# A change to a kernel

A Trainium2 kernel in raw Bass. Each change is traced through the code before it is run; then its result is given, and at the end why.

## The inputs

From the reference program:

~~~python
D_MODEL = 1024
BATCH = 1
SEQ = 1024
DEPTH = 1
DEC_BATCH = 8
DEC_SEQ = 16
PAST_LEN = 256
CHUNK = 64
MIX_WIDTH = D_MODEL
M_HEADS = 4
R_HEADS = 4
M_WIDTH = MIX_WIDTH // 2
R_WIDTH = MIX_WIDTH - M_WIDTH
M_DH = M_WIDTH // M_HEADS
R_DH = R_WIDTH // R_HEADS
IN_WIDTH = 4 * M_WIDTH + 2 * M_HEADS + 4 * R_WIDTH
I_OFF = 4 * M_WIDTH
F_OFF = I_OFF + M_HEADS
ROPE_BASE = 10000.0
PEER_HEADS = 8
PEER_NKEYS = 128
PEER_NEXP = PEER_NKEYS * PEER_NKEYS
PEER_DQ = 256
PEER_TOPK = 16
PEER_BLOCK = 128
LN_EPS = 1e-5
HEAD_EPS = 1e-6
ALPHA = (2.0 * DEPTH) ** 0.25
BETA = (8.0 * DEPTH) ** -0.25
kernel_name = "hymba_mlstm_retention_peer_stream_step"
F32 = jnp.float32
_drawn_inputs = setup_inputs
def setup_inputs(seed: int = 0) -> dict:
    key = jax.random.key(seed)
    ks = jax.random.split(key, 24)
    nrm = lambda k, shp, s: jax.random.normal(k, shp, F32) * s
    D = D_MODEL
    b_in = nrm(ks[10], (DEPTH, IN_WIDTH), 0.02)
    b_in = b_in.at[:, F_OFF:F_OFF + M_HEADS].add(jnp.linspace(3.0, 6.0, M_HEADS))
    w_in = nrm(ks[9], (DEPTH, D, IN_WIDTH), D ** -0.5)
    vcols = jnp.zeros((IN_WIDTH,), F32).at[2 * M_WIDTH:3 * M_WIDTH].set(1.0)
    vcols = vcols.at[F_OFF + M_HEADS + 2 * R_WIDTH:F_OFF + M_HEADS + 3 * R_WIDTH].set(1.0)
    w_in = w_in * (1.0 + (BETA - 1.0) * vcols)
    return {
        "x_prompt": nrm(ks[0], (BATCH, SEQ, D), 1.0),
        "x_sample": nrm(ks[1], (DEC_BATCH, DEC_SEQ, D), 1.0),
        "c_prompt": nrm(ks[2], (BATCH, D), 1.0),
        "c_sample": nrm(ks[3], (DEC_BATCH, D), 1.0),
        "state_mlstm_C": nrm(ks[4], (DEPTH, DEC_BATCH, M_HEADS, M_DH, M_DH), 0.1),
        "state_mlstm_n": nrm(ks[5], (DEPTH, DEC_BATCH, M_HEADS, M_DH), 0.5),
        "state_mlstm_m": nrm(ks[6], (DEPTH, DEC_BATCH, M_HEADS), 0.5),
        "state_ret_S": nrm(ks[7], (DEPTH, DEC_BATCH, R_HEADS, R_DH, R_DH), 0.1),
        "w_ada": nrm(ks[8], (DEPTH, D, 6 * D), D ** -0.5),
        "b_ada": nrm(ks[11], (DEPTH, 6 * D), 0.02),
        "w_in": w_in,
        "b_in": b_in,
        "head_g": 1.0 + nrm(ks[12], (DEPTH, MIX_WIDTH), 0.02),
        "w_out": nrm(ks[13], (DEPTH, MIX_WIDTH, D), BETA * MIX_WIDTH ** -0.5),
        "ln1_g": 1.0 + nrm(ks[14], (DEPTH, D), 0.02),
        "ln1_b": nrm(ks[15], (DEPTH, D), 0.02),
        "w_pq": nrm(ks[16], (DEPTH, D, PEER_HEADS * PEER_DQ), D ** -0.5),
        "sub_keys": nrm(ks[17], (DEPTH, 2, PEER_NKEYS, PEER_DQ // 2), (PEER_DQ // 2) ** -0.5),
        "expert_u": nrm(ks[18], (DEPTH, PEER_NEXP, D), D ** -0.5),
        "expert_v": nrm(ks[19], (DEPTH, PEER_NEXP, D), BETA * PEER_HEADS ** -0.5),
        "ln2_g": 1.0 + nrm(ks[20], (DEPTH, D), 0.02),
        "ln2_b": nrm(ks[21], (DEPTH, D), 0.02),
    }
def setup_inputs(seed=0):
    import zlib
    import numpy as np
    out = dict(_drawn_inputs(seed))
    spreads = {}
    factors = {'head_g': 63.976, 'ln2_g': 24.513, 'ln2_b': 23.392}
    for name, (base, spread) in spreads.items():
        noise = np.random.default_rng([zlib.crc32(name.encode()), seed]).standard_normal(out[name].shape)
        drawn = base * np.exp(spread * noise) if base else spread * noise
        out[name] = __import__('jax').numpy.asarray(drawn.astype(out[name].dtype))
    for name, factor in factors.items():
        out[name] = (out[name] * factor).astype(out[name].dtype)
    return out
~~~

## The kernel

This version passes the check below. Parts that the changes do not touch are left out, as marked.

~~~python
from contextlib import ExitStack
import concourse.bass as bass
from concourse import mybir
F32 = mybir.dt.float32
U32 = mybir.dt.uint32
F32R = mybir.dt.float32r
ALU = mybir.AluOpType
ACT = mybir.ActivationFunctionType
AX = mybir.AxisListType.X
P = 128
D = 1024
KC = D // P
SEQ, SEQS, SLEN = 1024, 8, 16
NP = SEQ // P
NB = NP + 1
SB = NB - 1
# ... lines 17 to 25 left out
ALPHA = 2.0 ** 0.25
# ... lines 27 to 35 left out
HC = 2 * PH
# ... lines 37 to 78 left out
    ds = [np.where(lows.T, np.exp(lg[h] * np.maximum(diff, 0)), 0) for h in range(H)]
# ... lines 80 to 86 left out
class Order:
    def __init__(self, eng):
        self.eng, self.sem = eng, OWN[eng.engine]
        self.restart()
    def link(self, ins):
        self.n += 1
        ins.then_inc(self.sem, 1)
        self.eng.wait_ge(self.sem, self.n)
    def restart(self):
        self.eng.sem_clear(self.sem)
        self.n = 0
def alone(eng):
    eng.sem_inc(TICK[eng.engine], 1)
TICK, OWN = {}, {}
def build(nc, a, o):
    with ExitStack() as top:
        def sem(name):
            return top.enter_context(nc.semaphore(name))
        def dram(name, shape):
            return nc.dram_tensor(name, shape, F32).ap()
        for eng in (nc.scalar, nc.vector, nc.gpsimd):
            TICK[eng.engine] = sem(f"tick_{len(TICK)}")
        for eng in (nc.vector, nc.gpsimd):
            OWN[eng.engine] = sem(f"order_{len(OWN)}")
        mod_d = dram("mod_d", [9, 6 * D])
        x1_d = dram("x1_d", [NTOK, D])
# ... lines 113 to 125 left out
        with ExitStack() as late:
            def keep(name, shape, dt=F32):
                return late.enter_context(nc.sbuf_tensor(name, shape, dt))
            experts, gates = keep("experts", [P, NG + 1, SLOTS], U32), keep("gates", [P, NG, SLOTS])
            with nc.sbuf_tensor("h2T", [P, KC, TD + P], F32) as h2T:
# ... lines 131 to 133 left out
            acc = keep("acc", [P, NB, D])
# ... lines 135 to 138 left out
def load_mod_rows(eng, dst, mod_d, part, b, done):
    cols = slice(part * D, (part + 1) * D)
    if b < NP:
        eng.dma_start(dst, mod_d[0, cols].partition_broadcast(P)).then_inc(done, 16 * SEQS)
    else:
        for s in range(SEQS):
            eng.dma_start(dst[s * SLEN:(s + 1) * SLEN, :],
                          mod_d[1 + s, cols].partition_broadcast(SLEN)).then_inc(done, 16)
def modulation_phase(nc, a, sem, mod_d, cst, ones, const):
    WCOL = 512
    NCB = 6 * D // WCOL
    NBUF = 3
    ident = const("ident")
    with ExitStack() as ctx:
        def sb(name, shape):
            return ctx.enter_context(nc.sbuf_tensor(name, shape, F32))
# ... lines 155 to 160 left out
        cps = ctx.enter_context(nc.psum_tensor("cps", [P, KC, 9], F32))
        mps = ctx.enter_context(nc.psum_tensor("mod_ps", [9, 2, WCOL], F32))
# ... lines 163 to 205 left out
        def _(pe):
            pe.wait_ge(silu_done, 1)
            pe.wait_ge(in_loaded, 64)
            for k in range(KC):
                mm = pe.transpose(cps[:, k, :], c9[:, k * P:(k + 1) * P], ident[0:9, 0:9])
            mm.then_inc(cT_ps, 1)
            pe.wait_ge(cT_done, 1)
            for c in range(NCB):
# ... lines 214 to 216 left out
                for k in range(KC):
                    mm = pe.matmul(mps[:, c % 2, :], cT[:, k, :], wa[:, c % NBUF, k, :],
                                   start=(k == 0), stop=(k == KC - 1))
                mm.then_inc(prod_done, 1)
def mixer_phase(nc, a, o, sem, mod_d, cst, ones, const, hB, gB):
    _, _, C_p, n_p, m_p, S_p, C_s, n_s, m_s, S_s = o
    ident = const("ident")
    with ExitStack() as ctx:
        def sb(name, shape):
            return ctx.enter_context(nc.sbuf_tensor(name, shape, F32))
        def ps(name, shape):
            return ctx.enter_context(nc.psum_tensor(name, shape, F32))
# ... lines 229 to 234 left out
        G = {n: sb("g_" + n, [P, NB, H]) for n in
# ... lines 236 to 245 left out
        with ExitStack() as c2:
            def sb2(name, shape):
                return c2.enter_context(nc.sbuf_tensor(name, shape, F32))
            NX = 4
            xb = sb2("xb", [P, NX, D])
            sh, sc = sb2("sh", [P, D]), sb2("sc", [P, D])
            st, mv, sd, rs = sb2("st", [P, 2, 2, 6]), sb2("mv", [P, 2, 2]), sb2("sd", [P, 2, 1]), sb2("rs", [P, 2, 1])
            x_in = [sem(f"a_x{i}") for i in range(NX)]
            rows_in = sem("a_rows")
            var_ready, sd_ready, h_ready, hT_ps, hT_done = (sem("a_var"), sem("a_sd"), sem("a_h"), sem("a_hTp"),
# ... lines 256 to 266 left out
            def _(sp):
                for b in range(NB):
# ... lines 269 to 274 left out
                    if b == 1:
                        sp.dma_start(wg[:, :, :], a["w_in"][0, :, GATE0:RET0].rearrange("(k p) n -> p k n", p=P)
                                     ).then_inc(g_in, 16)
                        sp.dma_start(bg[:, :], a["b_in"][0, GATE0:RET0].partition_broadcast(P)).then_inc(g_in, 16)
                        for q in range(SEQS):
                            sp.dma_start(G["mp"][q * SLEN:(q + 1) * SLEN, SB, :],
                                         a["state_mlstm_m"][0, q, :].partition_broadcast(SLEN)).then_inc(g_in, 16)
                sp.dma_start(tab[:, :], a["consts"][:, NKEEP:NCONST]).then_inc(rows_in, 16)
                sp.wait_ge(h_ready, NP)
                sp.wait_ge(rows_in, 16 * (2 * SEQS + 1))
                load_mod_rows(sp, sh[:, :], mod_d, 0, SB, rows_in)
                load_mod_rows(sp, sc[:, :], mod_d, 1, SB, rows_in)
                sp.wait_ge(rows_in, 16 * (4 * SEQS + 1))
            @block.scalar
            def _(act):
                for b in range(NB):
                    act.wait_ge(var_ready, b + 1)
                    act.activation(sd[:, b % 2, :], mv[:, b % 2, 1:2], ACT.Sqrt).then_inc(sd_ready, 1)
# ... lines 293 to 296 left out
            def _(dve):
                own = Order(dve)
                def stats(b):
                    dve.wait_ge(x_in[b % NX], 16 * (b // NX + 1))
                    for i in range(2):
                        ins = dve.bn_stats(st[:, b % 2, i, :], xb[:, b % NX, i * 512:(i + 1) * 512])
                    own.link(ins)
                    own.link(dve.bn_aggr(mv[:, b % 2, :], st[:, b % 2, :, :]))
                    dve.tensor_scalar(mv[:, b % 2, 1:2], mv[:, b % 2, 1:2], LN_EPS, None, ALU.add).then_inc(var_ready, 1)
                stats(0)
                for b in range(NB):
# ... lines 308 to 319 stand in the diff
                    pe.wait_ge(hT_done, b + 1)
                    for k in range(KC):
                        mm = pe.matmul(gps[:, b, :], hT[:, k, b * P:(b + 1) * P], wg[:, k, :],
                                       start=(k == 0), stop=(k == KC - 1))
                    return mm
                for b in range(NB):
                    pe.wait_ge(h_ready, b + 1)
                    if b >= 2:
                        pe.wait_ge(hT_done, b - 1)
                    for k in range(KC):
                        mm = pe.transpose(hold[b % 2][k // 4][:, k % 4, :], xb[:, b % NX, k * P:(k + 1) * P], ident)
                    mm.then_inc(hT_ps, 1)
                    if b == 2:
                        pe.wait_ge(g_in, 16 * (2 + SEQS))
                    if b >= 2:
                        gate_product(b - 2)
                for b in range(NB - 2, NB):
                    mm = gate_product(b)
                mm.then_inc(gate_ps, 1)
        with ExitStack() as c2:
# ... lines 340 to 360 left out
            def _(pe):
# ... lines 362 to 373 left out
                pe.matmul(ends[:, SB, :], const("last", P, P), bR[:, SB, :], start=True, stop=True).then_inc(end_ps, 1)
# ... lines 375 to 378 left out
            def _(act):
# ... lines 380 to 382 left out
                act.activation(g["t"], g["t"], ACT.Ln, bias=1.0).then_inc(ln_ready, 1)
# ... lines 384 to 442 left out
        with ExitStack() as c2:
            def sb2(name, shape):
                return c2.enter_context(nc.sbuf_tensor(name, shape, F32))
# ... lines 446 to 461 left out
            w_in_ = [sem(f"c_w{i}") for i in range(2)]
            cs_in = [sem(f"c_cs{i}") for i in range(2)]
            z_done, z_taken, z_ready = sem("c_z"), sem("c_zt"), sem("c_zr")
# ... lines 465 to 481 left out
            def rounds(eng, body):
                for grp in range(2):
                    with eng.Fori(0, H // 2) as i:
                        body(grp, i)
# ... lines 486 to 492 left out
            def _(sp):
                def body(grp, i):
                    for hh in range(2):
                        head = 4 * grp + 2 * i + hh
                        h = 2 * i + hh
                        sp.wait_ge(z_done, NB * (head + 1))
                        sp.wait_ge(z_taken, NB * (head + 1))
                        for dst, src in weights(hh, grp, h):
                            sp.dma_start(dst, src).then_inc(w_in_[hh], 16)
                        sp.wait_ge(state_free[hh], 2 * grp + i + 1)
                        src = a["state_ret_S"] if grp else a["state_mlstm_C"]
                        sp.dma_start(Cs[:, hh, :, 0:DH],
                                     src[0, :, bass.ds(h, 1), :, :].rearrange("b h d e -> d (b h) e")
                                     ).then_inc(cs_in[hh], 16)
                        if not grp:
                            sp.dma_start(Cs[:, hh, :, DH:VW],
                                     a["state_mlstm_n"][0, :, bass.ds(h, 1), :].rearrange("b h d -> d (b h)").unsqueeze(2),
                                     allow_slow_non_contiguous=True).then_inc(cs_in[hh], 16)
# ... lines 511 to 521 left out
                def body(grp, i):
                    for hh in range(2):
                        n = 36 * grp + 18 * i + NB * hh
                        h = 2 * i + hh
                        oc, on, ocs, ons = (S_p, n_p, S_s, n_s) if grp else (C_p, n_p, C_s, n_s)
                        pool.wait_ge(c_ready, n + NP + 1)
                        alone(pool)
                        pool.dma_start(oc[0, 0, bass.ds(h, 1), :, :].rearrange("h d e -> d (h e)"), C[:, hh, 0:DH]
                                       ).then_inc(stored[hh], 16)
                        if not grp:
                            pool.dma_start(n_p[0, 0, bass.ds(h, 1), :].rearrange("h d -> d h"), C[:, hh, DH:VW],
                                           allow_slow_non_contiguous=True).then_inc(stored[hh], 16)
                        pool.wait_ge(c_ready, n + NB + 1)
                        alone(pool)
                        pool.dma_start(ocs[0, :, bass.ds(h, 1), :, :].rearrange("b h d e -> d (b h) e"),
                                       Cs[:, hh, :, 0:DH]).then_inc(stored[hh], 16)
                        if not grp:
                            pool.dma_start(n_s[0, :, bass.ds(h, 1), :].rearrange("b h d -> d (b h)").unsqueeze(2),
                                           Cs[:, hh, :, DH:VW], allow_slow_non_contiguous=True).then_inc(stored[hh], 16)
                        pool.wait_ge(stored[hh], stores_before(grp, i + 1))
                        pool.sem_inc(state_free[hh], 1)
# ... lines 543 to 596 left out
                def body(grp, i):
                    project(grp, i, 0)
                    for j in range(STEPS):
                        if j + 1 < STEPS:
                            project(grp, i, j + 1)
                        small(grp, i, j)
# ... lines 603 to 606 left out
                def body(grp, i):
                    for j in range(STEPS):
                        n = 36 * grp + 18 * i + j
                        hh, b, pb = j // NB, j % NB, j % 2
                        head = 4 * grp + 2 * i + hh
                        vw = DH if grp else VW
                        act.wait_ge(qk_done, n + 1)
                        if b == SB:
                            for s in range(SEQS):
                                act.activation(qTs[:, s, s * SLEN:(s + 1) * SLEN], qk_ps[:, 0, s * SLEN:(s + 1) * SLEN],
                                               ACT.Copy)
                        act.activation(qT[:, :, :], qk_ps[:, 0:2, :], ACT.Copy).then_inc(qk_copied, 1)
                        if not grp:
                            act.wait_ge(mrow_done, n + 1)
                            alone(act)
                            act.activation(dm[:, :], m_ps[:, 0, :], ACT.Exp,
                                           bias=G["a"][:, b, bass.ds(2 * i + hh, 1)]).then_inc(dm_ready, 1)
                        act.activation(gB[:, b, bass.ds(head * DH, DH)], zc[:, pb, 2 * DH:3 * DH],
                                       ACT.Copy)
                        act.wait_ge(num_done, n + 1)
                        act.wait_ge(c_ready, n + 1)
                        alone(act)
                        scale = (const("interR", H * (b == SB), H)[:, bass.ds(2 * i + hh, 1)] if grp
                                 else G["inter"][:, b, bass.ds(2 * i + hh, 1)])
                        act.activation(xo[:, 0:vw], xo_ps[:, 0:vw], ACT.Copy, scale=scale).then_inc(inter_ready, 1)
                rounds(act, body)
            @block.vector
            def _(dve):
# ... lines 635 to 703 left out
                def body(grp, i):
                    own.restart()
                    for j in range(STEPS):
                        step(grp, i, j)
                rounds(dve, body)
def output_phase(nc, a, sem, mod_d, x1_d, h2_d, const, hB, gB):
    ident = const("ident")
    NH = 2 * H
    with ExitStack() as ctx:
        def sb(name, shape):
            return ctx.enter_context(nc.sbuf_tensor(name, shape, F32))
        wo = sb("wo", [P, KC, D])
        hg, l1g, l1b = sb("hg", [P, D]), sb("l1g", [P, D]), sb("l1b", [P, D])
        g1, sc2, sh2 = sb("g1", [P, D]), sb("sc2", [P, D]), sb("sh2", [P, D])
        xb = sb("xo_x", [P, 2, D])
        y = sb("y", [P, D])
        eps = sb("eps", [P, 2])
        yT = sb("yT", [P, KC, P])
        x1 = sb("x1", [P, 2, D])
        h2 = sb("h2", [P, 2, D])
        st, mv, sd = sb("st3", [P, NH, 6]), sb("mv3", [P, NH, 2]), sb("sd3", [P, NH])
        st2, mv2, sd2 = sb("st32", [P, 2, 6]), sb("mv32", [P, 2]), sb("sd32", [P, 1])
        tps = [ctx.enter_context(nc.psum_tensor(f"t3{i}", [P, 4, P], F32)) for i in range(2)]
        ops = [ctx.enter_context(nc.psum_tensor(f"o3{i}", [P, D], F32)) for i in range(2)]
        w_in_, rows_in, x_in = sem("d_w"), sem("d_rows"), [sem("d_x0"), sem("d_x1")]
# ... lines 729 to 731 left out
        eps_ready, var_ready, sd_ready = sem("d_eps"), sem("d_var"), sem("d_sd")
        x1_ready, h2_ready = sem("d_x1r"), sem("d_h2")
# ... lines 734 to 753 left out
        def _(pool):
# ... lines 755 to 762 left out
            for b in range(NB):
# ... lines 764 to 766 left out
                pool.wait_ge(h2_ready, b + 1)
                pool.dma_start(x1_d[rows, :], x1[:, b % 2, :]).then_inc(stored[b % 2], 16)
# ... lines 769 to 772 left out
        def _(act):
            def root(n, dst, var, which):
                act.wait_ge(var_ready, n)
                act.activation(dst, var, ACT.Sqrt, bias=eps[:, which:which + 1]).then_inc(sd_ready, 1)
# ... lines 777 to 783 left out
            for b in range(NB):
                act.activation(gB[:, b, MW:D], gB[:, b, MW:D], ACT.Silu).then_inc(sig_ready, 1)
            act.wait_ge(eps_ready, 2)
# ... lines 787 to 801 left out
        def _(pe):
            for b in range(NB):
                pe.wait_ge(y_ready, b + 1)
                for k in range(KC):
                    mm = pe.transpose(tps[k // 4][:, k % 4, :], y[:, k * P:(k + 1) * P], ident)
                mm.then_inc(yT_ps, 1)
                pe.wait_ge(yT_done, b + 1)
                if b == 0:
                    pe.wait_ge(w_in_, 64)
                if b >= 2:
                    pe.wait_ge(x1_ready, b - 1)
                for c in range(2):
                    for k in range(KC):
                        mm = pe.matmul(ops[b % 2][:, c * 512:(c + 1) * 512], yT[:, k, :],
                                       wo[:, k, c * 512:(c + 1) * 512], start=(k == 0), stop=(k == KC - 1))
                mm.then_inc(o_done, 1)
        @block.vector
        def _(dve):
            own = Order(dve)
            asked = [0]
            def ask(ins):
                asked[0] += 1
                ins.then_inc(var_ready, 1)
                return asked[0]
            def stats(src):
                for i in range(2):
# ... lines 828 to 837 stand in the diff
                own.link(ins)
                for h in range(NH):
                    ins = dve.bn_aggr(mv[:, h, :], st[:, h, :])
                return ask(ins)
            def heads(n, b):
                dve.wait_ge(sd_ready, n)
                own.link(dve.reciprocal(sd[:, :], sd[:, :]))
                if b >= 1:
                    dve.wait_ge(yT_ps, b)
                for h in range(NH):
                    cols = slice(h * DH, (h + 1) * DH)
                    ins = dve.tensor_scalar(y[:, cols], hB[:, b, cols], mv[:, h, 0:1], sd[:, h:h + 1],
                                            ALU.subtract, ALU.mult)
# ... lines 851 to 856 left out
            for b in range(NB):
                xv, hv = x1[:, b % 2, :], h2[:, b % 2, :]
                if b >= 2:
                    dve.wait_ge(stored[b % 2], 32 * (b // 2))
                dve.wait_ge(rows_in, 16 * (3 if b < NP else 6) * SEQS)
                dve.wait_ge(o_done, b + 1)
                own.link(dve.tensor_tensor(hv, ops[b % 2][:, :], g1[:, :], ALU.mult))
                dve.wait_ge(x_in[b % 2], 16 * (b // 2 + 1))
                ins = dve.scalar_tensor_tensor(hv, xb[:, b % 2, :], ALPHA, hv, ALU.mult, ALU.add)
                ins.then_inc(x1_ready, 1)
                dve.wait_ge(x1_ready, b + 1)
# ... lines 868 to 882 stand in the diff
    QUADS = P // 4
    with ExitStack() as ctx:
        def sb(name, shape, dt=F32):
            return ctx.enter_context(nc.sbuf_tensor(name, shape, dt))
        wq = sb("wq", [P, KC, HC * P])
        keysT = sb("keysT", [P, 2, P])
        h2 = sb("r_h2", [P, D])
        qT = sb("r_qT", [P, HC, P])
        S, S2 = sb("r_S", [P, HC, NK]), sb("r_S2", [P, HC, NK])
# ... lines 892 to 894 left out
        sv, si, sif = sb("sv", [P, HC, TOPK]), sb("si", [P, HC, TOPK], U32), sb("sif", [P, HC, TOPK])
# ... lines 896 to 905 left out
        qps = [ctx.enter_context(nc.psum_tensor(f"q4{i}", [P, 4, P], F32)) for i in range(2)]
        sps = ctx.enter_context(nc.psum_tensor("s4", [P, HC, NK], F32))
        wps = [ctx.enter_context(nc.psum_tensor(f"w4{i}", [P, 4, NK], F32)) for i in range(2)]
        w_in_, keys_in, kT_ps, kT_done = [sem(f"r_w{i}") for i in range(4)], sem("r_keys"), sem("r_kTp"), sem("r_kT")
        blk_in, h2T_ps, h2T_done, q_ps, q_done, s_ps, s_done, s_free = (
# ... lines 911 to 916 left out
            [sem("r_ws0"), sem("r_ws1")])
        block = ctx.enter_context(nc.Block())
        def rounds(eng, body):
            body(0, 1, True, False)
            with eng.Fori(1, ND) as b:
# ... lines 922 to 929 stand in the diff
        def _(sp):
            sp.dma_start(keys, a["sub_keys"][0].rearrange("c n d -> n c d")).then_inc(keys_in, 16)
            sp.dma_start(h2[:, :], h2_d[0:P, :]).then_inc(blk_in, 16)
            for j in range(4):
                cols = slice(4 * j * P, 4 * (j + 1) * P)
                sp.dma_start(wq[:, :, cols], a["w_pq"][0, :, cols].rearrange("(k p) n -> p k n", p=P)
                             ).then_inc(w_in_[j], 16)
            sp.wait_ge(h2T_ps, 1)
            sp.dma_start(h2[:, :], h2_d[P:2 * P, :]).then_inc(blk_in, 16)
            def body(b, slot, dense, table):
                if not (isinstance(b, int) and b + 2 >= NB):
                    sp.wait_ge(h2T_ps, b + 2)
                    sp.dma_start(h2[:, :], h2_d[bass.ds((b + 2) * P, P), :]).then_inc(blk_in, 16)
                if table:
                    for half in range(2):
                        sp.wait_ge(w_done, QUADS * (b - 1) + QUADS // 2 * (half + 1))
                        sp.dma_start(weight_d[:, :, bass.ds((b - 1) * P + half * HP, HP)].rearrange("i j t -> j i t"),
                                     stage[:, half, :, :]).then_inc(w_stored[half], 16)
            rounds(sp, body)
# ... lines 949 to 951 left out
        def _(pe):
            def front(b, slot, q):
                if q == 0:
                    pe.wait_ge(blk_in, 16 * b + 16)
                if q < 2:
                    for k in range(4):
                        at = (4 * q + k) * P
# ... lines 959 to 974 stand in the diff
                    if g == 0:
                        pe.wait_ge(q_done, 4 * b + 4)
                        pe.wait_ge(s_done, b)
                    for hc in range(4 * g, 4 * g + 4):
                        mm = pe.matmul(sps[:, hc, :], qT[:, hc, :], keysT[:, hc % 2, :], start=True, stop=True)
                    if g == 3:
                        mm.then_inc(s_ps, 1)
            pe.wait_ge(keys_in, 16)
            for c in range(2):
                mm = pe.transpose(qps[0][:, c, :], keys[:, c, :], ident)
# ... lines 985 to 992 stand in the diff
                    if table:
                        n = QUADS * (b - 1) + q
                        pe.wait_ge(hotJ_ready, n + 1)
                        pe.wait_ge(hotJ3_ready, n + 1)
                        pe.wait_ge(hotI_ready, n + 1)
                        if q >= 2:
                            pe.wait_ge(w_done, n - 1)
                        for t in range(4):
                            mm = pe.matmul(wps[q % 2][:, t, :], hotJ[:, q % 2, t, :], hotI[:, q % 2, t, :],
                                           start=True, stop=True)
                        mm.then_inc(w_ps, 1)
                    if slot is not None:
                        front(b + 1, slot, q)
                if dense:
                    pe.wait_ge(pick_ready, b + 1)
                    for c in range(3):
                        mm = pe.transpose(qps[0][:, c, :], pick[:, c, :], ident)
                    mm.then_inc(pickT_ps, 1)
                    pe.wait_ge(pickT_done, b + 1)
                    pe.wait_ge(w_done, QUADS * b)
            rounds(pe, body)
        @block.scalar
        def _(act):
            def front(b, slot, q):
                if q == 1:
                    act.wait_ge(h2T_ps, b + 1)
                    alone(act)
# ... lines 1020 to 1028 stand in the diff
                act.wait_ge(s_ps, b + 1)
                act.wait_ge(s_free, b)
                alone(act)
                for i in range(2):
                    cp = act.activation(S[:, 8 * i:8 * i + 8, :], sps[:, 8 * i:8 * i + 8, :], ACT.Copy)
                cp.then_inc(s_done, 1)
            act.wait_ge(kT_ps, 1)
            act.activation(keysT[:, :, :], qps[0][:, 0:2, :], ACT.Copy).then_inc(kT_done, 1)
# ... lines 1037 to 1039 left out
            def scaled(b, q):
                act.wait_ge(hotI_raw, QUADS * (b - 1) + q + 1)
                for t in range(4 * q, 4 * q + 4):
                    hot = hotI[:, q % 2, t % 4, :]
                    ins = act.activation(hot, hot, ACT.Copy, scale=pickT[:, 2, t:t + 1])
                ins.then_inc(hotI_ready, 1)
            def body(b, slot, dense, table):
                for q in range(QUADS):
                    if q == EXP0:
                        act.wait_ge(tv_ready, b + 1)
                        act.activation(gate, gate, ACT.Exp).then_inc(gexp, 1)
                    if table:
                        for nxt in ((0, 1) if q == 0 else (q + 1,)):
                            if nxt < QUADS:
                                scaled(b, nxt)
                        if q % (QUADS // 2) == 0:
                            act.wait_ge(w_stored[q // (QUADS // 2)], 16 * (b - 1))
                            alone(act)
                        act.wait_ge(w_ps, QUADS * (b - 1) + q + 1)
                        at = 4 * q % HP
                        act.activation(stage[:, 4 * q // HP, :, at:at + 4].rearrange("j i t -> j t i"),
                                       wps[q % 2][:, :, :], ACT.Copy).then_inc(w_done, 1)
                    if slot is not None:
                        front(b + 1, slot, q)
                if slot is not None:
                    scores(b + 1)
                if dense:
                    act.wait_ge(pickT_ps, b + 1)
                    act.activation(pickT[:, :, :], qps[0][:, 0:3, :], ACT.Copy).then_inc(pickT_done, 1)
# ... lines 1069 to 1083 left out
        def _(dve):
# ... lines 1085 to 1104 left out
            def body(b, slot, dense, table):
                own.restart()
                quads = iter(range(QUADS))
                def hot(count):
                    for q in range(QUADS):
                        if not table or count == 0:
                            return
                        q = next(quads, None)
                        if q is None:
                            return
                        count -= 1
                        if q == 0:
                            dve.wait_ge(pickT_done, b)
                        if q >= 2:
                            dve.wait_ge(w_ps, QUADS * (b - 1) + q - 1)
                        dve.tensor_scalar(hotJ[:, q % 2, 3, :], iota, pickT[:, 1, 4 * q + 3:4 * q + 4], None,
                                          ALU.is_equal).then_inc(hotJ3_ready, 1)
                        dve.tensor_tensor(hotI[:, q % 2, :, :], iota.unsqueeze(1).broadcast_to([P, 4, NK]),
                                          pickT[:, 0, 4 * q:4 * q + 4].unsqueeze(2).broadcast_to([P, 4, NK]),
                                          ALU.is_equal).then_inc(hotI_raw, 1)
                selections = [0]
                def between():
# ... lines 1127 to 1133 stand in the diff
                dve.tensor_copy(sif[:, :, :], si[:, :, :])
                v = sv[:, :, :].rearrange("p (h c) k -> p h c k", c=2)
                f = sif[:, :, :].rearrange("p (h c) k -> p h c k", c=2)
                shape = [P, PH, TOPK, TOPK]
                for dst, i0, i1, nj in ((cand[:, :, 0:4 * TOPK], 0, 4, TOPK), (cand[:, :, 4 * TOPK:NC], 4, TOPK, 4)):
                    part_shape = [P, PH, i1 - i0, nj]
                    ins = dve.tensor_tensor(dst.rearrange("p h (i j) -> p h i j", j=nj),
                                            v[:, :, 0, i0:i1].unsqueeze(3).broadcast_to(part_shape),
                                            v[:, :, 1, 0:nj].unsqueeze(2).broadcast_to(part_shape), ALU.add)
                own.link(ins)
                top16(tv, ti, cand, spare, PH, between)
                dve.tensor_tensor(gate, tv[:, :, :], tv[:, :, 0:1].broadcast_to([P, PH, TOPK]),
                                  ALU.subtract).then_inc(tv_ready, 1)
                hot(1)
# ... lines 1148 to 1153 left out
                own.link(dve.scalar_tensor_tensor(i, j, -12.0, i, ALU.add, ALU.max))
                own.link(dve.tensor_scalar(t, i, 4.0, 48.0, ALU.mult, ALU.add))
                own.link(dve.scalar_tensor_tensor(t, i, 16.0, t, ALU.mult, ALU.min))
                own.link(dve.tensor_tensor(j, place, t, ALU.subtract))
# ... lines 1158 to 1174 left out
                dve.sem_inc(s_free, 1)
# ... lines 1176 to 1187 left out
                dve.sem_inc(pick_ready, 1)
            dve.memset(experts[:, NG:NG + 1, :], 0)
            rounds(dve, body)
def expert_phase(nc, a, sem, h2_d, weight_d, const, h2T, h2T_parts, experts, gates, acc):
    ident = const("ident")
    GS = 4
    RS = NK // NG
# ... lines 1195 to 1197 left out
    NU = len(UNITS)
    VB = 4
    HT = TD // 2
    with ExitStack() as ctx:
        def sb(name, shape, dt=F32):
            return ctx.enter_context(nc.sbuf_tensor(name, shape, dt))
# ... lines 1204 to 1214 left out
        tps = ctx.enter_context(nc.psum_tensor("t5", [P, KC, P], F32))
        aps = [ctx.enter_context(nc.psum_tensor(f"a5{i}", [P, HT], F32)) for i in range(2)]
        vps = [ctx.enter_context(nc.psum_tensor(f"v5{i}", [P, 512], F32)) for i in range(VB)]
# ... lines 1218 to 1223 left out
        used = sem("x_used")
        block = ctx.enter_context(nc.Block())
        @block.sync
        def _(sp):
            with sp.Fori(0, NG) as g:
                sp.wait_ge(used, 2 * SLOTS * g)
                sp.dma_start(h2, h2_d[bass.ds(g * P + TD, P), :].rearrange("t (k p) -> t k p", p=P)).then_inc(h2_in, 16)
                for s in range(RS):
                    n, par = RS * g + s, s % 2
# ... lines 1233 to 1257 left out
        def _(pe):
            def products(g, s, lo, hi):
                gp = (s // GS + 1) % 2
                for u in range(lo, hi):
# ... lines 1262 to 1264 left out
                    for q in range(GS):
                        if u == 0:
                            pe.wait_ge(w_ready, 2 * RS * g + 2 * GS * (s // GS) + 2 * q + 2)
                        mm = pe.matmul(vps[(NU * (s // GS) + u) % VB][:, :], w[:, gp, q, t * P:(t + 1) * P],
# ... lines 1269 to 1274 left out
            with pe.Fori(0, NG) as g:
                for s in range(RS):
                    n, par = RS * g + s, s % 2
                    pe.wait_ge(u_in[par], 16 * (RS // 2) * g + 16 * (s // 2 + 1))
                    pe.wait_ge(u_lo, n)
                    for k in range(KC):
                        mm = pe.transpose(tps[:, k, :], ub[:, par, k * P:(k + 1) * P], ident)
# ... lines 1282 to 1286 left out
                    for c in range(2):
                        pe.wait_ge(gelu_done, 2 * n + c + 1)
                        for up, hp in ((0, 0), (0, 1), (1, 0)):
                            if c == 0 and up:
                                pe.wait_ge(u_lo, n + 1)
                            for k in range(KC):
                                mm = pe.matmul(aps[c][:, :], uT[:, up, k, :], hT[hp][:, k, c * HT:(c + 1) * HT],
# ... lines 1294 to 1298 left out
        def _(act):
            act.sem_inc(gelu_done, 2)
            act.activation(hT[0][:, :, :], h2T[:, :, 0:TD], ACT.Copy).then_inc(hi_done, 1)
            with act.Fori(0, NG) as g:
                for s in range(RS):
                    n, par = RS * g + s, s % 2
# ... lines 1305 to 1316 left out
        def _(dve):
            own = Order(dve)
            def take(g, s, u):
                t, h = UNITS[u]
                dve.wait_ge(v_ps, NU * (RS // GS) * g + NU * (s // GS) + u + 1)
                dst = acc[:, t, h * 512:(h + 1) * 512]
                dve.tensor_tensor(dst, vps[(NU * (s // GS) + u) % VB][:, :], dst, ALU.add).then_inc(v_taken, 1)
            def gathered(g, k):
# ... lines 1325 to 1332 left out
                dst = acc[:, bass.ds(g + ND, 1), :]
                src = ring[:, r:r + 1, :]
                if k == SLOTS:
                    dve.tensor_scalar(dst, src, wk, None, ALU.mult).then_inc(used, 1)
                else:
                    dve.wait_ge(used, 2 * SLOTS * g + k + RING)
                    dve.scalar_tensor_tensor(dst, src, wk, dst, ALU.mult, ALU.add).then_inc(used, 1)
# ... lines 1340 to 1345 left out
            dve.memset(acc[:, 0:ND, :], 0.0).then_inc(v_taken, VB)
            dve.sem_inc(uT_ps, 2)
# ... lines 1348 to 1350 left out
            with dve.Fori(0, NG) as g:
                own.restart()
                dve.tensor_copy(ev[:, :].unsqueeze(1), experts[:, bass.ds(g, 1), :]).then_inc(ev_ready, 1)
                dve.wait_ge(h2_in, 16 * g + 16)
                for s in range(RS):
                    n, par = RS * g + s, s % 2
                    if s == RS // 2:
                        dve.wait_ge(used, 2 * SLOTS * g + SLOTS + RING)
                        alone(dve)
                        dve.tensor_copy(eu[:, :].unsqueeze(1), experts[:, bass.ds(g + 1, 1), :]).then_inc(eu_ready, 1)
                        dve.wait_ge(wgelu_done, g + 1)
                        alone(dve)
                        own.link(dve.tensor_tensor(wgt[:, :].unsqueeze(1), wgt[:, :].unsqueeze(1),
                                                   gates[:, bass.ds(g, 1), :], ALU.mult))
                    dve.wait_ge(uT_done, n + 1)
                    dve.tensor_tensor(uT[:, 1, :, :], tps[:, :, :], uT[:, 0, :, :].bitcast(F32), ALU.subtract
# ... lines 1367 to 1372 left out
                    for c in range(2):
                        cols = slice(c * HT, (c + 1) * HT)
                        if c == 0:
                            dve.wait_ge(wt_in[par], 16 * (RS // 2) * g + 16 * (s // 2 + 1))
                        dve.wait_ge(gelu_done, 2 * n + c + 3)
                        dve.tensor_tensor(w[:, s // GS % 2, s % GS, cols], ga[:, cols], wt[:, par, cols], ALU.mult
                                          ).then_inc(w_ready, 1)
            for u in range(NU):
                take(NG, 0, u)
            dve.wait_ge(used, 2 * SLOTS * NG + RING)
# ... lines 1383 to 1475 stand in the diff
_OUTS = [(1, SEQ, D), (SEQS, SLEN, D), (1, 1, H, DH, DH), (1, 1, H, DH), (1, 1, H), (1, 1, H, DH, DH),
         (1, SEQS, H, DH, DH), (1, SEQS, H, DH), (1, SEQS, H), (1, SEQS, H, DH, DH)]
def kernel(**inputs):
    import numpy as np
    import concourse.bacc as bacc
# ... lines 1481 to 1492 left out
~~~

## The check

Each version is built for the chip and then run in the instruction-level simulator with its race detector on. The run must end, and the outputs must be finite and agree with the reference within bounds. A version can fail by a data race, a semaphore race, a deadlock, NaN or inf, wrong values, a read of memory that it has not written, or a refusal by the build. The simulator fills memory that was never written with NaN and refuses most reads of bytes that still belong to an earlier tile. The race detector takes semaphore waits and drains, with what follows from them, as order. Queue order serves between TensorE's matmuls and transposes, except in the row-tile case below; on another engine it does not order a compute instruction's write after an earlier compute instruction's read, whatever the distance. It also counts as data races, when nothing orders them, two engines on one PSUM bank and 32-partition quadrant, reads included; two matmuls from different row tiles of one tiling mode into one bank and quadrant; and two Pool instructions in which different Q7 cores both read or both write the same 16 partitions, the cores being counted from each operand's start partition. A wait on an engine's compute instruction covers its earlier compute instructions. Most reads of SBUF or PSUM bytes last written under another tensor's name are refused, padding included.

## Change 1, to the kernel above

~~~diff
--- before.py
+++ after.py
@@ -308,12 +308,12 @@
                     if b + 1 < NB:
                         stats(b + 1)
                     xv = xb[:, b % NX, :]
+                    dve.wait_ge(rows_in, 16 * (2 * SEQS if b < NP else 4 * SEQS + 1))
+                    dve.wait_ge(var_ready, b + 1)
+                    own.link(dve.scalar_tensor_tensor(xv, xv, mv[:, b % 2, 0:1], sc[:, :], ALU.subtract, ALU.mult))
                     dve.wait_ge(sd_ready, b + 1)
                     own.link(dve.reciprocal(rs[:, b % 2, :], sd[:, b % 2, :]))
-                    own.link(dve.tensor_scalar(xv, xv, mv[:, b % 2, 0:1], rs[:, b % 2, :], ALU.subtract, ALU.mult))
-                    dve.wait_ge(rows_in, 16 * (2 * SEQS if b < NP else 4 * SEQS + 1))
-                    own.link(dve.tensor_tensor(xv, xv, sc[:, :], ALU.mult))
-                    dve.tensor_tensor(xv, xv, sh[:, :], ALU.add).then_inc(h_ready, 1)
+                    dve.scalar_tensor_tensor(xv, xv, rs[:, b % 2, :], sh[:, :], ALU.mult, ALU.add).then_inc(h_ready, 1)
             @block.tensor
             def _(pe):
                 def gate_product(b):
@@ -828,10 +828,12 @@
                     ins = dve.bn_stats(st2[:, i, :], src[:, i * 512:(i + 1) * 512])
                 own.link(ins)
                 return ask(dve.bn_aggr(mv2[:, :], st2[:, :, :]))
-            def normalise(n, dst, src):
+            def normalise(n, dst, src, scale, shift):
+                dve.wait_ge(var_ready, n)
+                own.link(dve.scalar_tensor_tensor(dst, src, mv2[:, 0:1], scale[:, :], ALU.subtract, ALU.mult))
                 dve.wait_ge(sd_ready, n)
                 own.link(dve.reciprocal(sd2[:, :], sd2[:, :]))
-                own.link(dve.tensor_scalar(dst, src, mv2[:, 0:1], sd2[:, :], ALU.subtract, ALU.mult))
+                return dve.scalar_tensor_tensor(dst, dst, sd2[:, :], shift[:, :], ALU.mult, ALU.add)
             def heads_stats(b):
                 for h in range(NH):
                     ins = dve.bn_stats(st[:, h, :], hB[:, b, h * DH:(h + 1) * DH])
@@ -868,15 +870,11 @@
                 n1 = stats(hv)
                 if b + 2 < NB:
                     nh = heads_stats(b + 2)
-                normalise(n1, xv, hv)
-                own.link(dve.tensor_tensor(xv, xv, l1g[:, :], ALU.mult))
-                own.link(dve.tensor_tensor(xv, xv, l1b[:, :], ALU.add))
+                own.link(normalise(n1, xv, hv, l1g, l1b))
                 n2 = stats(xv)
                 if b + 2 < NB:
                     heads(nh, b + 2)
-                normalise(n2, hv, xv)
-                own.link(dve.tensor_tensor(hv, hv, sc2[:, :], ALU.mult))
-                dve.tensor_tensor(hv, hv, sh2[:, :], ALU.add).then_inc(h2_ready, 1)
+                normalise(n2, hv, xv, sc2, sh2).then_inc(h2_ready, 1)
                 dve.wait_ge(h2_ready, b + 1)
 def routing_phase(nc, a, sem, h2_d, weight_d, const, h2T, experts, gates):
     ident, iota = const("ident"), const("iota")
@@ -922,8 +920,9 @@
                 body(b, b + 1, True, True)
             for b in range(ND, NB):
                 body(b, ND if b < SB else None, False, b == ND)
-        Q0 = 4
-        S0 = Q0 + HC + 2
+        Q0 = 3
+        QN = 6
+        S0 = Q0 + -(-HC * KC // QN)
         EXP0 = 22
         PACE = 5
         @block.sync
@@ -959,16 +958,17 @@
                         mm = pe.transpose(qps[q][:, k, :], h2[:, at:at + P], ident)
                     if q == 1:
                         mm.then_inc(h2T_ps, 1)
-                hc = q - Q0
-                if 0 <= hc < HC:
-                    if hc == 0:
+                for m in range(max(0, QN * (q - Q0)), min(HC * KC, QN * (q - Q0 + 1))):
+                    hc, k = m // KC, m % KC
+                    if m == 0:
                         pe.wait_ge(h2T_done, b + 1)
-                    if hc >= 8 and hc % 4 == 0:
+                    if hc >= 8 and m % (4 * KC) == 0:
                         pe.wait_ge(q_done, 4 * b + hc // 4 - 1)
-                    for k in range(KC):
-                        mm = pe.matmul(qps[hc // 4 % 2][:, hc % 4, :], wq[:, k, hc * P:(hc + 1) * P],
-                                       h2T[:, k, bass.ds(slot * P, P)], start=(k == 0), stop=(k == KC - 1))
-                    if hc % 4 == 3:
+                    if isinstance(b, int) and b == 0 and m % (4 * KC) == 0:
+                        pe.wait_ge(w_in_[hc // 4], 16)
+                    mm = pe.matmul(qps[hc // 4 % 2][:, hc % 4, :], wq[:, k, hc * P:(hc + 1) * P],
+                                   h2T[:, k, bass.ds(slot * P, P)], start=(k == 0), stop=(k == KC - 1))
+                    if m % (4 * KC) == 4 * KC - 1:
                         mm.then_inc(q_ps, 1)
                 g = q - S0
                 if 0 <= g < 4:
@@ -985,8 +985,6 @@
             mm.then_inc(kT_ps, 1)
             pe.wait_ge(kT_done, 1)
             for q in range(QUADS):
-                if 0 <= q - Q0 < HC and (q - Q0) % 4 == 0:
-                    pe.wait_ge(w_in_[(q - Q0) // 4], 16)
                 front(0, 0, q)
             def body(b, slot, dense, table):
                 for q in range(QUADS):
@@ -1020,9 +1018,9 @@
                     for i in range(2):
                         cp = act.activation(h2T[:, 4 * i:4 * i + 4, bass.ds(slot * P, P)], qps[i][:, :, :], ACT.Copy)
                     cp.then_inc(h2T_done, 1)
-                hc = q - Q0
-                if 0 <= hc < HC and hc % 4 == 3:
-                    j = hc // 4
+                for j in range(4):
+                    if not QN * (q - Q0) < (j + 1) * 4 * KC <= QN * (q - Q0 + 1):
+                        continue
                     act.wait_ge(q_ps, 4 * b + j + 1)
                     act.activation(qT[:, 4 * j:4 * j + 4, :], qps[j % 2][:, :, :], ACT.Copy).then_inc(q_done, 1)
             def scores(b):
@@ -1127,7 +1125,6 @@
                     selections[0] += 1
                     if selections[0] % PACE == 0:
                         hot(1)
-                hot(1)
                 dve.wait_ge(s_done, b + 1)
                 alone(dve)
                 top16(sv, si, S, S2, HC, between)
@@ -1383,93 +1380,72 @@
             dve.wait_ge(v_taken, NU * (NK // GS + 1) + VB)
 def final_phase(nc, a, o, sem, mod_d, x1_d, acc):
     y_p, y_s = o[0], o[1]
+    NZ = 3
     with ExitStack() as ctx:
         def sb(name, shape):
             return ctx.enter_context(nc.sbuf_tensor(name, shape, F32))
         l2g, l2b, eps = sb("l2g", [P, D]), sb("l2b", [P, D]), sb("f_eps", [P, 1])
-        x1, g2, z = sb("f_x1", [P, 2, D]), sb("f_g2", [P, 2, D]), sb("f_z", [P, 2, D])
-        st, mv, sd = sb("f_st", [P, 2, 2, 6]), sb("f_mv", [P, 2, 2]), sb("f_sd", [P, 2])
-        g2_in, rows_in, blk_in = sem("f_g2"), sem("f_rows"), [sem("f_in0"), sem("f_in1")]
-        x_used, var_ready, sd_ready, z_ready, y_stored, eps_ready = (
-            sem("f_used"), sem("f_var"), sem("f_sd"), sem("f_z"), [sem("f_st0"), sem("f_st1")], sem("f_eps"))
+        x1, g2, z = sb("f_x1", [P, NZ, D]), sb("f_g2", [P, 2, D]), sb("f_z", [P, NZ, D])
+        st, mv, sd = sb("f_st", [P, 2, 2, 6]), sb("f_mv", [P, NB, 2]), sb("f_sd", [P, NB])
+        g2_in, rows_in, blk_in = sem("f_g2"), sem("f_rows"), [sem(f"f_in{i}") for i in range(NZ)]
+        x_used, var_ready, sd_ready, z_ready, eps_ready = (
+            sem("f_used"), sem("f_var"), sem("f_sd"), sem("f_z"), sem("f_eps"))
+        y_stored = [sem(f"f_st{i}") for i in range(NZ)]
         block = ctx.enter_context(nc.Block())
-        def rounds(eng, body):
-            with eng.Fori(0, NP // 2) as r:
-                for par in range(2):
-                    body(r * 2 + par, r, par)
-            body(SB, NP // 2, 0)
         @block.sync
         def _(sp):
-            sp.sem_inc(x_used, 2)
+            sp.dma_start(x1[:, 0, :], x1_d[0:P, :]).then_inc(blk_in[0], 16)
             load_mod_rows(sp, g2[:, 0, :], mod_d, 5, 0, g2_in)
             load_mod_rows(sp, g2[:, 1, :], mod_d, 5, SB, g2_in)
-            def body(b, r, par):
-                sp.wait_ge(x_used, b + 1)
-                sp.dma_start(x1[:, par, :], x1_d[bass.ds(b * P, P), :]).then_inc(blk_in[par], 16)
-            rounds(sp, body)
+            for b in range(1, NB):
+                if b >= NZ:
+                    sp.wait_ge(x_used, b - NZ + 1)
+                sp.dma_start(x1[:, b % NZ, :], x1_d[b * P:(b + 1) * P, :]).then_inc(blk_in[b % NZ], 16)
+                if b == 1:
+                    for dst, src in ((l2g, "ln2_g"), (l2b, "ln2_b")):
+                        sp.dma_start(dst[:, :], a[src][0].partition_broadcast(P)).then_inc(rows_in, 16)
         @block.gpsimd
         def _(pool):
-            own = Order(pool)
             pool.memset(eps[:, :], LN_EPS).then_inc(eps_ready, 1)
-            pool.dma_start(l2g[:, :], a["ln2_g"][0].partition_broadcast(P)).then_inc(rows_in, 16)
-            pool.dma_start(l2b[:, :], a["ln2_b"][0].partition_broadcast(P)).then_inc(rows_in, 16)
-            pool.wait_ge(rows_in, 32)
-            def body(b, r, par):
-                own.restart()
+            for b in range(NB):
                 pool.wait_ge(z_ready, b + 1)
-                alone(pool)
-                own.link(pool.tensor_tensor(z[:, par, :], z[:, par, :], l2g[:, :], ALU.mult))
-                own.link(pool.tensor_tensor(z[:, par, :], z[:, par, :], l2b[:, :], ALU.add))
-                if isinstance(b, int):
-                    pool.dma_start(y_s.rearrange("b t d -> (b t) d"), z[:, par, :]).then_inc(y_stored[par], 16)
-                else:
-                    alone(pool)
-                    pool.dma_start(y_p[0, bass.ds(b * P, P), :], z[:, par, :]).then_inc(y_stored[par], 16)
-            rounds(pool, body)
-            pool.wait_ge(y_stored[0], 16 * (NB // 2 + 1))
-            pool.wait_ge(y_stored[1], 16 * (NB // 2))
+                dst = y_p[0, b * P:(b + 1) * P, :] if b < NP else y_s.rearrange("b t d -> (b t) d")
+                pool.dma_start(dst, z[:, b % NZ, :]).then_inc(y_stored[b % NZ], 16)
+            for i in range(NZ):
+                pool.wait_ge(y_stored[i], 16 * len(range(i, NB, NZ)))
         @block.scalar
         def _(act):
             act.wait_ge(eps_ready, 1)
-            def body(b, r, par):
+            for b in range(NB):
                 act.wait_ge(var_ready, b + 1)
-                act.activation(sd[:, par:par + 1], mv[:, par, 1:2], ACT.Sqrt, bias=eps[:, :]).then_inc(sd_ready, 1)
-            rounds(act, body)
+                act.activation(sd[:, b:b + 1], mv[:, b, 1:2], ACT.Sqrt, bias=eps[:, :]).then_inc(sd_ready, 1)
         @block.vector
         def _(dve):
             own = Order(dve)
-            def add(b, r, par, before, which=0):
-                v = z[:, par, :]
-                dve.wait_ge(blk_in[par], 16 * r + 16)
-                if before is not None:
-                    dve.wait_ge(y_stored[par], 16 * before)
-                    alone(dve)
-                own.link(dve.tensor_tensor(z[:, par:par + 1, :], acc[:, bass.ds(b, 1), :],
-                                           g2[:, which:which + 1, :], ALU.mult))
-                own.link(dve.scalar_tensor_tensor(v, x1[:, par, :], ALPHA, v, ALU.mult, ALU.add))
+            def add(b):
+                v = z[:, b % NZ, :]
+                if b >= NZ:
+                    dve.wait_ge(y_stored[b % NZ], 16 * (b // NZ))
+                own.link(dve.tensor_tensor(v, acc[:, b, :], g2[:, b // NP, :], ALU.mult))
+                dve.wait_ge(blk_in[b % NZ], 16 * (b // NZ + 1))
+                own.link(dve.scalar_tensor_tensor(v, x1[:, b % NZ, :], ALPHA, v, ALU.mult, ALU.add))
                 dve.sem_inc(x_used, 1)
                 for i in range(2):
-                    ins = dve.bn_stats(st[:, par, i, :], v[:, i * 512:(i + 1) * 512])
+                    ins = dve.bn_stats(st[:, b % 2, i, :], v[:, i * 512:(i + 1) * 512])
                 own.link(ins)
-                dve.bn_aggr(mv[:, par, :], st[:, par, :, :]).then_inc(var_ready, 1)
-            def normalise(b, par):
+                dve.bn_aggr(mv[:, b, :], st[:, b % 2, :, :]).then_inc(var_ready, 1)
+                dve.wait_ge(var_ready, b + 1)
+            dve.wait_ge(g2_in, 2 * 16 * SEQS)
+            add(0)
+            dve.wait_ge(rows_in, 32)
+            for b in range(NB):
+                if b + 1 < NB:
+                    add(b + 1)
+                v = z[:, b % NZ, :]
                 dve.wait_ge(sd_ready, b + 1)
-                alone(dve)
-                v = z[:, par, :]
-                own.link(dve.reciprocal(sd[:, par:par + 1], sd[:, par:par + 1]))
-                dve.tensor_scalar(v, v, mv[:, par, 0:1], sd[:, par:par + 1], ALU.subtract, ALU.mult).then_inc(z_ready, 1)
-            def body(r, which):
-                add(r * 2 + 1, r, 1, r)
-                normalise(r * 2, 0)
-                add(r * 2 + 2, r + 1, 0, r + 1, which)
-                normalise(r * 2 + 1, 1)
-            dve.wait_ge(g2_in, 2 * 16 * SEQS)
-            add(0, 0, 0, None)
-            with dve.Fori(0, NP // 2 - 1) as r:
-                own.restart()
-                body(r, 0)
-            body(NP // 2 - 1, 1)
-            normalise(SB, 0)
+                own.link(dve.scalar_tensor_tensor(v, v, mv[:, b, 0:1], l2g[:, :], ALU.subtract, ALU.mult))
+                own.link(dve.reciprocal(sd[:, b:b + 1], sd[:, b:b + 1]))
+                dve.scalar_tensor_tensor(v, v, sd[:, b:b + 1], l2b[:, :], ALU.mult, ALU.add).then_inc(z_ready, 1)
 _INS = ["x_prompt", "x_sample", "c_prompt", "c_sample", "state_mlstm_C", "state_mlstm_n", "state_mlstm_m",
         "state_ret_S", "w_ada", "b_ada", "w_in", "b_in", "head_g", "w_out", "ln1_g", "ln1_b", "w_pq", "sub_keys",
         "expert_u", "expert_v", "ln2_g", "ln2_b"]
~~~

### Trace

1. The diff in order.
 - Mixer: mean-subtract is fused with `sc`, scaling with `sh`. It touches `xb`, `mv`, `rs`, `rows_in`, `var_ready`.
 - Output phase: `normalise` takes scale and shift, with the same fusion. It touches `mv2`, `sd2`, `x1`, `h2`.
 - Routing: `Q0` 4→3, `QN = 6`, `S0` 22→25. Query matmuls are spread six per step over `qps`; the `w_in_` waits move; ACT's copy steps move.
 - Routing DVE: the leading `hot(1)` is removed.
 - Final phase: loops unrolled, `NZ = 3` slots for `x1` and `z`, per-block `mv`/`sd`, affine part moved from Pool to DVE, `l2g`/`l2b` loaded by SP.

2. Mixer values. `(xv - mean) * sc`, then `xv * rs + sh`, equals the old `((xv - mean) * rs) * sc + sh` apart from rounding. Both scalars are `[P, 1]` and all operands start at partition 0, so no quadrant mismatch arises.

3. Mixer order. Can `mv[:, b % 2, 0:1]` be stale? `bn_aggr` is linked inside `stats(b)`, so it has finished. `stats(b+2)` rewrites the slot one trip later, after the linked first STT. `rs` is read by the unlinked last STT of b, and `reciprocal` of b+2 comes after later links on DVE, which cover it. The Trainium skill's VectorE page says a DRAIN does not make same-engine read-after-write safe. Here the first STT and the reciprocal are both linked before the last STT, so that warning is met.

4. Mixer waits. For b = 8 the DVE waits `rows_in` at 16*33 = 528 before `sd_ready`. SP reloads after `h_ready` reaches 8, which is met by b = 7. No cycle forms. Both `sc` and `sh` readers of b = 7 precede that increment. For b < 8 the threshold is 256. The `tab` load could only blur it if issued before block 0's wait. The lines that pace SP's x loads are left out. The DVE wait sits before the same `h_ready` increments as before.

5. Output phase. `normalise(n1, xv, hv, l1g, l1b)` waits `var_ready` n1, which covers `bn_aggr` into `mv2`. The extra `heads_stats` request only raises the count by one on the same engine. The first STT is linked, so `stats(xv)` may rewrite `mv2`. ACT rewrites `sd2` for n2 only after `var_ready` n2, which follows the linked second STT. For n2 the last STT increments `h2_ready`, which DVE waits for. Writes to `xv` and `hv` still follow `dve.wait_ge(stored[b % 2], ...)`. Closed.

6. Query schedule. HC*KC = 128, and ceil(128/6) = 22, so S0 = 25 and score groups run at q = 25..28, inside 32. At q = 3, m = 0..5; at q = 8, m = 30..35; at q = 13, m = 60..65; at q = 24, m = 126, 127. Every m is covered once. `q_ps` rises at m = 31, 63, 95, 127, in steps 8, 13, 18, 24.

7. ACT's condition. j = 0: 30 < 32 <= 36 gives q = 8. j = 1: 60 < 64 <= 66 gives 13. j = 2: 90 < 96 <= 96 gives 18. j = 3: 126 < 128 <= 132 gives 24. These match the PE steps exactly, each once.

8. Can PE and ACT block each other over `qps`? At q = 13 PE issues m = 63 with its increment, then m = 64 waits for `q_done` 4b+1, produced by ACT at step 8. m = 96 falls at q = 19 and waits for 4b+2, produced at ACT step 13. Scores at q = 25 wait for 4b+4, produced at ACT step 24 from PE step 24. All waits point backward. The bank being copied is never the one being written, because j and j+1 use different banks and j+2 waits.

9. Accumulation flags. A group is now split over steps with `wps` matmuls between. The PSUM page of the Trainium skill says `first_mm` clears a whole bank × quadrant. `wps` is a different bank, and inside one `qps` bank each hc completes its eight k before the next start. No partial sum is lost. The transposes of `pick` into `qps[0]` come after `q_done` 4b+4.

10. Weights at block 0. `isinstance(b, int) and b == 0` waits `w_in_[hc // 4]` at m = 0, 32, 64, 96, before each quarter's first read. `front(0, 0, q)` passes the integer 0. The loop bodies use b+1 and rely on those waits having passed.

11. Removed `hot(1)`. Does anything lose its order? It carried `pickT_done` b before the first selection. The selection reads `S`, covered by `s_done` b+1, which the previous body's `scores` supplies. `pick` is written much later, after the q = 0 hot that still waits for `pickT_done`.

12. Could fewer early hots starve ACT? ACT at step `EXP0` = 22 has needed `scaled(22)`, hence hots 0..22, 23 of them, before `gexp`. The other direction allows hots up to q = 24 before `tv_ready`, which fewer calls only ease. The number of `between` calls and the hots near the `gexp` wait are left out, so this residual risk stays open.

13. Final phase loads. `g2_in` gets 128 + 128 = 256, matching `2 * 16 * SEQS`. `rows_in` gets 32 from two DMAs and is waited in full. SP at b = 3 waits `x_used` 1, raised after the linked STT that read slot 0; b = 8 waits 6. `blk_in[i]` gets 16, 32, 48, never two loads in flight per slot.

14. Final slots of `z`. `add(3)` runs in trip 2 and waits `y_stored[0]` 16, from block 0's store after `z_ready` 1 of trip 0. `add(8)` waits `y_stored[2]` 32, from block 5, finished in trip 5. The last trip calls no add. Pool ends on 48 for each of three slots, three stores each.

15. Final arithmetic order. `bn_aggr` is waited by `var_ready` b+1, which also frees `st[:, b % 2]`. ACT writes `sd[:, b]` and DVE inverts it after `sd_ready` b+1, linked, before the last STT. `g2[:, b // NP]` picks row 0 for b = 0..7 and 1 for b = 8. `(v - mean) * l2g * rstd + l2b` is right. Extra space is about 8 KiB in a phase holding roughly 125 KiB of named data plus constants, far below the limit.

16. Weighing. No certain fault appears. The riskiest new access is the PE write of m = 64 and m = 96 into a `qps` bank ACT reads, closed by `pe.wait_ge(q_done, 4 * b + hc // 4 - 1)`. What remains is a possible hang from hot pacing on unprinted lines. A pass is expected.

Verdict before the run: it passes the check (chance of passing: 85 in 100).

### Result

The version passed the check.

## Why change 1 passed

A near version failed with a semaphore race:

~~~text
SemaphoreRace: DVE (I-17638) waits for semaphore $243 f_g2 >= 128, which can be met by SP (I-17564) (incremented it to 128) and also by SP (I-17568) (incremented it to 144), SP (I-17569) (incremented it to 160), SP (I-17570) (incremented it to 176), SP (I-17571) (incremented it to 192), SP (I-17572) (incremented it to 208), SP (I-17573) (incremented it to 224), SP (I-17574) (incremented it to 240), SP (I-17575) (incremented it to 256): on hardware the wait may pass after either.
~~~

From that version to this one:

~~~diff
--- before.py
+++ after.py
@@ -1397,4 +1397,5 @@
             sp.dma_start(x1[:, 0, :], x1_d[0:P, :]).then_inc(blk_in[0], 16)
             load_mod_rows(sp, g2[:, 0, :], mod_d, 5, 0, g2_in)
+            load_mod_rows(sp, g2[:, 1, :], mod_d, 5, SB, g2_in)
             for b in range(1, NB):
                 if b >= NZ:
@@ -1404,5 +1405,4 @@
                     for dst, src in ((l2g, "ln2_g"), (l2b, "ln2_b")):
                         sp.dma_start(dst[:, :], a[src][0].partition_broadcast(P)).then_inc(rows_in, 16)
-                    load_mod_rows(sp, g2[:, 1, :], mod_d, 5, SB, g2_in)
         @block.gpsimd
         def _(pool):
@@ -1427,5 +1427,4 @@
                 if b >= NZ:
                     dve.wait_ge(y_stored[b % NZ], 16 * (b // NZ))
-                dve.wait_ge(g2_in, 16 * SEQS * (2 if b == SB else 1))
                 own.link(dve.tensor_tensor(v, acc[:, b, :], g2[:, b // NP, :], ALU.mult))
                 dve.wait_ge(blk_in[b % NZ], 16 * (b // NZ + 1))
@@ -1437,4 +1436,5 @@
                 dve.bn_aggr(mv[:, b, :], st[:, b % 2, :, :]).then_inc(var_ready, 1)
                 dve.wait_ge(var_ready, b + 1)
+            dve.wait_ge(g2_in, 2 * 16 * SEQS)
             add(0)
             dve.wait_ge(rows_in, 32)
~~~

The easiest place to break is the final phase's row semaphore. `load_mod_rows` gives `g2_in` 128 from one DMA for block 0, then eight increments of 16 for block `SB`, 256 in all. This version issues both loads up front and has the vector engine wait once, `dve.wait_ge(g2_in, 2 * 16 * SEQS)`, before `add(0)`. Only the complete sum reaches 256, so no subset of the nine DMAs can satisfy it.

The near version issued the second load in the `b == 1` branch and waited for `16 * SEQS * (2 if b == SB else 1)`. SP can reach that branch without waiting for any vector wait on 128. The message shows it: DVE waits for `f_g2 >= 128`, met by I-17564 at 128 and also by I-17568 to I-17575 at 144 to 256. The rule comes from the message: a wait must not be satisfiable by a further increment that is ordered neither after the wait nor after the increments that the wait counts. The Trainium skill's DMA page gives the hardware side: two DMAs in flight on one semaphore can let a wait pass before the earlier one has fully landed.

The other final-phase sums follow the same pattern. `rows_in` totals 32 and is awaited at 32. Each `blk_in` slot is reloaded only after `x_used` shows that its earlier load was awaited.

The trace in hindsight. The forecast was right. Step 13 decided it: 128 + 128 = 256, matching `2 * 16 * SEQS`. It did not say that a wait on a partial sum, with the later loads ordered neither after it nor after the load it counts, would be a semaphore race, which is the near version's fault, and step 16 ranked the `qps` reuse as riskiest instead. Steps 4 and 12 rested partly on left-out lines: the pacing of SP's x loads around the `tab` increment, and the number of hots before the `gexp` wait. Step 11's claim on when `pick` is written also used lines not printed. The pass settles these doubts for the checker: no semaphore race on the mixer's `rows_in`, and no deadlock from dropping `hot(1)`.

To carry over. When several DMAs share one semaphore and loads are moved or loops unrolled, check for each wait whether later increments can be in flight before it has passed; if they can, and they are not ordered after the increments that the wait counts, only a wait on the full sum is unambiguous.
